# A change to a kernel

A Trainium2 kernel in raw Bass. Each change is traced through the code before it is run; then its result is given, and at the end why.

## The inputs

From the reference program:

~~~python
D_MODEL = 1024
BATCH = 1
SEQ = 128
DEPTH = 1
DEC_BATCH = 1
DEC_SEQ = 512
PAST_LEN = 128
GRID_W = 64
EPS = 1e-6
HY_CH = 512
HY_SHORT = 3
HY_EMB = 33
HY_FILT_HID = 64
HY_MIN_DECAY = math.log(1e-2) / 1.5
HY_MAX_DECAY = math.log(1e-2) / 0.3
GLA_HEADS = 4
GLA_DK = 64
GLA_DV = 128
GLA_KEY = GLA_HEADS * GLA_DK
GLA_VAL = GLA_HEADS * GLA_DV
GLA_RANK = 16
GLA_GATE_NORM = 16.0
GLA_CHUNK = 64
MIX_W = HY_CH + GLA_VAL
IN_COLS = 3 * HY_CH + 2 * GLA_KEY + 2 * GLA_VAL + 2 * GLA_RANK
PEER_HEADS = 8
PEER_NKEYS = 128
PEER_EXPERTS = PEER_NKEYS * PEER_NKEYS
PEER_DQ = 256
PEER_TOPK = 16
PEER_BLOCK = 128
kernel_name = "hyena_gla_peer_diffusion_step"
~~~

The reference program's inputs, by name, type and shape:

~~~text
x_prompt: float32 [1, 128, 1024]
x_sample: float32 [1, 512, 1024]
state_gla: float32 [1, 1, 2, 4, 64, 128]
c: float32 [1, 1024]
c_ctx: float32 [1024]
w_ada: float32 [1, 1024, 6144]
b_ada: float32 [1, 6144]
norm_pre1: float32 [1, 1024]
norm_post1: float32 [1, 1024]
norm_pre2: float32 [1, 1024]
norm_post2: float32 [1, 1024]
w_in: float32 [1, 1024, 3104]
hy_conv_w: float32 [1, 3, 1536]
hy_conv_b: float32 [1, 1536]
hf_w1: float32 [1, 33, 64]
hf_b1: float32 [1, 64]
hf_w2: float32 [1, 64, 64]
hf_b2: float32 [1, 64]
hf_w3: float32 [1, 64, 1024]
hf_freq: float32 [1, 64]
hy_bias: float32 [1, 512]
gla_w2_f: float32 [1, 16, 256]
gla_b_f: float32 [1, 256]
gla_w2_b: float32 [1, 16, 256]
gla_b_b: float32 [1, 256]
gla_norm: float32 [1, 128]
w_out: float32 [1, 1024, 1024]
peer_wq: float32 [1, 1024, 2048]
peer_keys: float32 [1, 8, 2, 128, 128]
peer_u: float32 [1, 16384, 1024]
peer_v: float32 [1, 16384, 1024]
~~~

## The kernel

This version passes the check below. Parts that the changes do not touch are left out, as marked.

~~~python
import math
from contextlib import ExitStack
import numpy as np
import concourse.bass as bass
from concourse import mybir
ALU = mybir.AluOpType
ACT = mybir.ActivationFunctionType
AX_X = mybir.AxisListType.X
F32 = mybir.dt.float32
F32R = mybir.dt.float32r
U32 = mybir.dt.uint32
BF16 = mybir.dt.bfloat16
P = 128
D = 1024
KD = D // P
LP, LS = 128, 512
T = LP + LS
TH = T // 2
NT = T // P
HY = 512
CT = HY // P
SHORT = 3
ROW = 64
EMB, HID = 33, 64
DK, DV, HEADS = 64, 128, 4
RANK = 16
LRB = 32
LRM = LRB + RANK
GATE_NORM = 16.0
EPS = 1e-6
W_V, W_OG, W_QK, W_LR = 2048, 2560, 1536, 3072
PH, NKEYS, TOPK = 8, 128, 16
HP = 2 * PH
HK = PH * TOPK
NBLK = 128
KiB = 1024
NEG = -3.0e38
C_BADA = 0
# ... lines 39 to 42 left out
C_CW = C_POST2 + KD
C_CB = C_CW + SHORT * 3 * CT
C_HB = C_CB + 3 * CT
C_GB = C_HB + CT
C_ALL = C_GB + 4
NADA = 12
ADA_1, ADA_2 = 4, 10
BLK_A = 48
QUADS = [3, 3, 2] * 4
RING = 8
GRP = 4
POOL_QUADS = [sum(QUADS[:b + 1]) - 1 for b in range(len(QUADS))]
MIX_ORDER = [("mix", 0), ("mix", 1), ("mix", 2), ("turn", 0), ("mix", 3), ("turn", 1), ("mix", 4), ("turn", 2),
             ("turn", 3), ("ada", 10), ("turn", 4), ("ada", 11)]
EO = ("Ec", "Oc", "Es", "Os")
FT = LS // 2 // P
KD_1 = 2
KV_ORDER = [(0, "f"), (0, "b"), (1, "f"), (4, "b"), (2, "f"), (3, "b"), (3, "f"), (2, "b")]
def seq_of(tile):
    return 0 if tile == 0 else 1
def bass_hybrid_layer(nc, x, cvec, w_ada, w_in, w_out, w_q, cols, hfcols, hf_w1, hf_w2, hf_w3,
                      gla_w2, gnorm, state, keys_t, u_t, v_tab, zfeat, decay, tab_fwd, tab_inv, tab_p,
                      masks, ident_d, iota_d, out, out_state):
    a_dram = nc.dram_tensor("gelu_scratch", [NBLK, P, T], F32, kind="Internal").ap()
    g_dram = nc.dram_tensor("gate_scratch", [NBLK, P, T], F32, kind="Internal").ap()
    ctx = ExitStack()
    with ctx:
        base = 17 * KiB
        def at(name, kib, shape, dt=F32):
            return nc.alloc_sbuf_tensor_at(name, shape, dt, offset=int(base + kib * KiB))
        def sem(name):
            return ctx.enter_context(nc.semaphore(name))
# ... lines 75 to 106 left out
        la = at("la", 138, [P, 4, T])
        bc = at("bc", 128, [P, 4, T])
        eq = at("eq", 158, [P, 4, T])
        ek = at("ek", 168, [P, 4, T])
        keT = at("keT", 178, [P, NT, 4, 128])
        am = at("am", 138, [P, 2, 2, 512])
        s_cur = at("s_cur", 188, [P, 2, 2, 128])
        spd = at("spd", 20, [P, 2, 4, 2, 2, 128])
        o_sb = at("o_sb", 148, [P, NT, 512])
        osq = at("osq", 146, [P, HEADS, DV])
        lr_sb = at("lr_sb", 178, [LRM, T])
        mix_sb = at("mix_sb", 148, [P, NT, D])
        diag = at("diag", 168, [P, 2, 512])
        sq_scr = at("sq_scr", 172, [P, D])
        h2T = at("h2T", 128, [P, KD, T])
        scores = at("scores", 148, [P, NT, HP, NKEYS])
        keysT = at("keysT", 188, [P, HP, NKEYS])
        qbuf = at("qbuf", 28, [P, 2, T])
        qwhi = at("qwhi", 128, [P, 2, KD, 128], F32R)
        qwlo = at("qwlo", 136, [P, 2, KD, 128], F32R)
        srep = at("srep", 128, [P, NKEYS])
        crep = at("crep", 128.5, [P, 256])
        cand = at("cand", 129.5, [P, PH, 16, 16])
        oneh = at("oneh", 137.5, [P, HK, 16])
        cols_hk = at("cols_hk", 28, [P, 4, T])
        uraw = at("uraw", 80, [P, 4, KD, 128])
        uhi = at("uhi", 96, [P, 2, KD, 128], F32R)
        ulo = at("ulo", 104, [P, 2, KD, 128], F32R)
        aout = at("aout", 112, [P, 4, T])
        eB = at("eB", 122, [P, RING, 128], BF16)
        eA = at("eA", 124, [P, 3, RING, 128], BF16)
        g3col = at("g3col", 130, [P, T])
        iota_b = at("iota_b", 132.5, [P, 128], BF16)
        part = at("part", 133, [P, 2, 128], BF16)
        rest = at("rest", 133.5, [P, 128])
        eBp = at("eBp", 134, [P, 2, 4, 128], BF16)
        jcur = at("jcur", 138, [P, 128])
        gst = at("gst", 139, [P, 2, 128, 64])
        gin = at("gin", 28, [P, 4, T])
        yacc = at("yacc", 38, [P, NT, D])
        whi = [at("whi0", 122, [P, GRP, T], F32R), at("whi1", 58, [P, GRP, T], F32R)]
        wlo = [at("wlo0", 132, [P, GRP, T], F32R), at("wlo1", 68, [P, GRP, T], F32R)]
        vhi = [at("vhi0", 142, [P, GRP, D], F32R), at("vhi1", 78, [P, GRP, D], F32R)]
        vlo = [at("vlo0", 158, [P, GRP, D], F32R), at("vlo1", 94, [P, GRP, D], F32R)]
        vraw = at("vraw", 174, [P, 4, D])
        ain = at("ain", 190, [P, 4, T])
        place = [203 * KiB]
        def small(name, shape, dt=F32):
            n = int(np.prod(shape[1:])) * 4
            t = nc.alloc_sbuf_tensor_at(name, shape, dt, offset=base + place[0])
            place[0] += (n + 31) // 32 * 32
            return t
        ident = small("ident", [P, 128])
        iota = small("iota", [P, 128])
        colv = small("colv", [P, C_ALL])
        mod = small("mod", [P, 6 * KD, 2])
        scale1 = small("scale1", [P, KD, 2])
        scale2 = small("scale2", [P, KD, 2])
        gcol = small("gcol", [P, 2, KD, 2])
        cs = small("cs", [P, KD, 2])
        cin = small("cin", [P, KD, 2])
        stat = small("stat", [P, 4, 24])
        er = small("er", [P, 4, NT])
        ones_m = small("ones_m", [P, 128])
        assert base + place[0] <= 229344, place
        w_lr = at("w_lr", 70, [P, KD, LRM])
        tabp = at("tabp", 199, [P, 4, 128])
        hbend = at("hbend", 201, [P, 4, NT])
        mask = at("mask", 201.25, [P, 2, 128])
        hfc = at("hfc", 202.25, [HID, 3])
        fw1 = at("fw1", 197, [EMB, HID])
        fw2 = at("fw2", 197.5, [HID, HID])
        modrow = at("modrow", 36, [2, 2, 512])
        zf = at("zf", 60, [EMB, T])
        ft = at("ft", 64, [HID, 2, T])
        gw2 = at("gw2", 183, [LRM, 256])
        gnrow = at("gnrow", 202.5, [P, 128])
        st_out = at("st_out", 36, [P, 2, 2, 128])
        sval = at("sval", 28 + 10.5, [P, HP, 16])
        sidx = at("sidx", 128 - 1, [P, HP, 16], U32)
        selw = at("selw", 188, [P, NT, 3, HK])
        work = at("work", 198, [P, 6, HK])
        itopf = at("itopf", 201, [P, HP, 16])
        ps = ctx.enter_context(nc.psum_tensor("ps", [P, 8, 512], F32))
        order = ["fa_p", "fa_s", "ada0", "fb_p", "fb_s", "ada1", "adc0", "ada2"]
        order += [f"fc{t}{d}" for t in range(NT) for d in "fb"]
        order += ["adc1", "ada3", "adc2", "adc3"]
        def spectra(name, f0, f1):
            return [f"{name}{f}{d}" for f in range(f0, f1) for d in (EO if f else "cs")]
        order += spectra("kd", 0, KD_1)
        order += ["tr1_p0", "tr1_p1"] + [f"tr1_{k}" for k in range(KD)]
        order += spectra("kd", KD_1, 1 + FT)
        order += [f"hy{c}{s}" for c in range(3 * CT) for s in "ps"]
        order += [f"v{t}" for t in range(NT)]
        order += [f"zt{t}" for t in range(NT)]
        order += spectra("zd", 0, 1 + FT)
        order += ["lrp", "lrs"]
        order += [f"qk{c}{s}" for c in (0, 1) for s in "ps"]
        order += [f"yi{c}{s}" for c in range(CT) for s in "ps"]
        order += [f"qk{c}{s}" for c in (2, 3) for s in "ps"]
        order += [f"la{j}{s}" for j in range(4) for s in "ps"]
        for i in range(ADA_1, ADA_2):
            order += [f"ada{i}"] + ([f"adc{i - 1}"] if i > ADA_1 else [])
        order += [f"adc{ADA_2 - 1}"]
        order += [f"og{t}" for t in range(NT)]
        order += [f"kT{c}" for c in range(NT)]
        order += [f"kv{c}{d}" for c, d in KV_ORDER]
        for c in range(NT):
            order += [f"at{c}0", f"at{c}1"] + ([f"o{c - 1}"] if c else [])
        order += [f"o{NT - 1}"]
        order += [f"gr0{s}{h}" for s in range(2) for h in range(2)]
        order += ["ot0", "mx00"] + [f"ot{c}" for c in range(1, NT)] + ["mx10"]
        for kind, t in MIX_ORDER[1:]:
            order += {"mix": [f"mx0{t}", f"mx1{t}"], "turn": [f"tr2_{t}0", f"tr2_{t}1"], "ada": [f"ada{t}"]}[kind]
        order += ["adc10", "adc11"]
        for h in range(HP):
            order += [f"q{h}p", f"q{h}s"]
            if h == 0:
                order += [f"gr1{s}{h_}" for s in range(2) for h_ in range(2)]
            else:
                order += [f"sc{h-1}p", f"sc{h-1}s"]
        order += [f"sc{HP-1}p", f"sc{HP-1}s"]
        unit = {u: n for n, u in enumerate(order)}
        assert len(unit) == len(order)
        bank_full = sem("bank_full")
        drained = [sem(f"drained{b}") for b in range(8)]
        def bank(u, a=0, b=512):
            return ps[:, unit[u] % 8, a:b]
        def wait_bank_free(eng, u):
            if unit[u] >= 8:
                eng.wait_ge(drained[unit[u] % 8], unit[u] // 8)
        def wait_unit(eng, u):
            eng.wait_ge(bank_full, unit[u] + 1)
        def drain_of(u):
            return drained[unit[u] % 8]
        def wait_drained(eng, u):
            eng.wait_ge(drained[unit[u] % 8], unit[u] // 8 + 1)
        ld_small = sem("ld_small")
        ld_filt = sem("ld_filt")
        ld_dec = sem("ld_dec")
        ld_x = sem("ld_x")
        ld_tab = sem("ld_tab")
        ld_lr = sem("ld_lr")
        ld_gw = sem("ld_gw")
        ld_state = sem("ld_state")
        ld_xr = sem("ld_xr")
        ld_keys = sem("ld_keys")
        w_landed = [sem(f"w_landed{i}") for i in range(3)]
        const_ready = sem("const_ready")
        w_lr_clear = sem("w_lr_clear")
        cs_ready = sem("cs_ready")
        modrow_ready = sem("modrow_ready")
        f_arg = sem("f_arg")
        f_sin = sem("f_sin")
        kpm_ready = sem("kpm_ready")
        kcs_ready = sem("kcs_ready")
        ssq1 = sem("ssq1")
        ms1 = sem("ms1")
        rt1 = sem("rt1")
        xn_ready = sem("xn_ready")
        z_ready = sem("z_ready")
        hyc1 = sem("hyc1")
        y_ready = sem("y_ready")
        hy_done = sem("hy_done")
        ax_ready = sem("ax_ready")
        ln_done = sem("ln_done")
        hb_ready = sem("hb_ready")
        bc_ready = sem("bc_ready")
        er_ready = sem("er_ready")
        exp_done = sem("exp_done")
        qe_ready = sem("qe_ready")
        am_ready = sem("am_ready")
        am_used = sem("am_used")
        sp_ready = sem("sp_ready")
        spd_zero = sem("spd_zero")
        st_out_ready = sem("st_out_ready")
        o_ssq = sem("o_ssq")
        o_ms = sem("o_ms")
        o_rt = sem("o_rt")
        o_ready = sem("o_ready")
        gate_ready = sem("gate_ready")
        diag_ready = sem("diag_ready")
        mix_ssq = sem("mix_ssq")
        mix_ms = sem("mix_ms")
        mix_rt = sem("mix_rt")
        x1_ready = sem("x1_ready")
        x1_ssq = sem("x1_ssq")
        x1_ms = sem("x1_ms")
        x1_rt = sem("x1_rt")
        xn2_ready = sem("xn2_ready")
        h2_ready = sem("h2_ready")
        h2hi_ready = sem("h2hi_ready")
        h2lo_ready = sem("h2lo_ready")
        qwhi_ready = sem("qwhi_ready")
        qwlo_ready = sem("qwlo_ready")
        st_done = sem("st_done")
        seq_dve = sem("seq_dve")
        seq_act = sem("seq_act")
        loads = []
        loads += [("ada", i) for i in range(ADA_1)] + [("in", 0), ("in", 512), ("in", 1024), ("in", W_V), ("in", W_QK)]
        loads += [("ada", i) for i in range(ADA_1, ADA_2)] + [("in", W_OG), ("out", 0), ("out", 512)]
        loads += [("ada", i) for i in range(ADA_2, NADA)]
        loads += [("q", 512 * i) for i in range(4)]
        wslot = {l: n for n, l in enumerate(loads)}
        def last_unit(l):
            kind, i = l
            if kind == "ada":
                return f"ada{i}"
            if kind == "out":
                return f"mx{i // 512}{NT - 1}"
            if kind == "q":
                return f"q{i // P + 3}s"
            return {0: "hy3s", 512: "hy7s", 1024: "hy11s", W_V: f"v{NT - 1}", W_OG: f"og{NT - 1}", W_QK: "qk3s"}[i]
        def wtile(l):
            return wring[:, wslot[l] % 3]
        def wait_w(eng, l):
            eng.wait_ge(w_landed[wslot[l] % 3], 16 * (wslot[l] // 3 + 1))
        scols = slice(LP, T)
        def seq_cols(s):
            return (0, LP) if s == "p" else (LP, T)
        g_stored = [sem(f"g_stored{b}") for b in range(2)]
        a_stored = [sem(f"a_stored{b}") for b in range(4)]
# ... lines 329 to 360 left out
        NB_BODY_A, NB_BODY_B = 4, len(QUADS)
        IT_A, IT_B = BLK_A // NB_BODY_A, T // P
        BLK_C = BLK_A + IT_B * NB_BODY_B
        BLK_G = NBLK - 2 * GRP
        BLK_L = BLK_C + 7
# ... lines 366 to 368 left out
        def loop(eng, n, body, *more):
            body(0, True, *more)
            with eng.Fori(1, n) as it:
                body(it, False, *more)
        def y_bank(uu):
            return (4 + uu % 5) % 8
        block = ctx.enter_context(nc.Block())
        @block.sync
        def _(sp_):
            def small_load(dst, src, s):
                sp_.dma_start(dst, src).then_inc(s, 16)
# ... lines 380 to 387 left out
            def load_w(l):
                kind, i = l
                n = wslot[l]
                if n >= 3:
                    wait_unit(sp_, last_unit(loads[n - 3]))
                src, c0 = {"ada": (w_ada, 512 * i), "in": (w_in, i), "out": (w_out, i), "q": (w_q, i)}[kind]
                sp_.dma_start(wtile(l), src.rearrange("(k p) n -> p k n", p=P)[:, :, c0:c0 + 512]
                              ).then_inc(w_landed[n % 3], 16)
# ... lines 396 to 427 left out
            def load_u(n, slot):
                sp_.dma_start(uraw[:, slot], u_t[bass.ds(n, 1)].rearrange("o p k e -> p (o k) e")
                              ).then_inc(u_landed[slot], 16)
            def store_a(n, slot):
                sp_.wait_ge(gelu_done, n + 1)
                sp_.dma_start(a_dram[bass.ds(n, 1)].rearrange("o p t -> p (o t)"), aout[:, slot]
                              ).then_inc(a_stored[slot], 16)
# ... lines 435 to 437 left out
            def step_a(it, first, b0, nb, last):
                for b in range(nb):
                    n = it * nb + b + b0
                    store_a(n, b % 4)
                    if not last:
                        sp_.wait_ge(uhi_ready, n + 1)
                        sp_.wait_ge(ulo_ready, n + 1)
                        load_u(n + 4, b % 4)
            loop(sp_, IT_A, lambda it, first: step_a(it, first, 0, NB_BODY_A, False))
            HALF = NB_BODY_B // 2
            def store_g(c, half, part_):
                ii = slice(64 * part_, 64 * part_ + 64)
                sp_.dma_start(g_dram.rearrange("i p (c t) -> c p i t", t=64)[bass.ds(c, 1)]
                              .rearrange("o p i t -> (o p) i t")[:, ii], gst[:, half, ii]).then_inc(g_stored[half], 16)
# ... lines 452 to 506 left out
        def _(pe):
            def rows(t):
                return slice(t * P, (t + 1) * P)
            def transposes(u, pieces):
                wait_bank_free(pe, u)
                for j, a in enumerate(pieces):
                    last = pe.transpose(bank(u, j * P, (j + 1) * P), a, ident[:])
                last.then_inc(bank_full, 1)
            def both(up, us, m, pieces, wait=None):
                wait_bank_free(pe, up)
                wait_bank_free(pe, us)
                n = len(pieces)
                for j, (w, ap, as_) in enumerate(pieces):
                    p_ = pe.matmul(bank(up, 0, LP)[0:m], w, ap, start=(j == 0), stop=(j == n - 1))
                    s_ = pe.matmul(bank(us)[0:m], w, as_, start=(j == 0), stop=(j == n - 1))
                    if j == n - 1:
                        p_.then_inc(bank_full, 1)
                s_.then_inc(bank_full, 1)
            def ada(i):
                u = f"ada{i}"
                wait_w(pe, ("ada", i))
                wait_bank_free(pe, u)
                for k in range(KD):
                    last = pe.matmul(bank(u)[0:2], cs[:, k, :], wtile(("ada", i))[:, k, :], start=(k == 0), stop=(k == KD - 1))
                last.then_inc(bank_full, 1)
            def ada_cols(i):
                u = f"adc{i}"
                pe.wait_ge(modrow_ready, i + 1)
                wait_bank_free(pe, u)
                for c in range(4):
                    last = pe.transpose(bank(u, 2 * c, 2 * c + 2), modrow[:, i % 2, c * P:(c + 1) * P], ident[0:2, 0:2])
                last.then_inc(bank_full, 1)
# ... lines 539 to 584 left out
            for k in range(KD):
                wait_drained(pe, f"tr1_{k}")
            for c in range(3 * CT):
                l = ("in", 512 * (c // 4))
                if c % 4 == 0:
                    wait_w(pe, l)
                both(f"hy{c}p", f"hy{c}s", P,
                     [(wtile(l)[:, k, (c % 4) * P:(c % 4 + 1) * P], hT[:, k, 0:LP], hT[:, k, LP:T]) for k in range(KD)])
            def by_token(name, l):
                wait_w(pe, l)
                for t in range(NT):
                    u = f"{name}{t}"
                    wait_bank_free(pe, u)
                    for k in range(KD):
                        last = pe.matmul(bank(u), hT[:, k, rows(t)], wtile(l)[:, k, :], start=(k == 0), stop=(k == KD - 1))
                    last.then_inc(bank_full, 1)
            by_token("v", ("in", W_V))
            pe.wait_ge(z_ready, CT)
            for t in range(NT):
                n0 = LP + (t - 1) % 2 * 2 * P + (t - 1) // 2
                pos = slice(n0, n0 + 2 * P - 1, 2) if t else rows(0)
                transposes(f"zt{t}", [z[:, c, pos] for c in range(CT)])
            for t in range(NT):
                wait_drained(pe, f"zt{t}")
            spectrum("zd", lambda t: zt[:, t], lambda t: zt[:, t], 0, 1 + FT)
            pe.wait_ge(ld_lr, 16 * 5)
            both("lrp", "lrs", LRM, [(w_lr[:, k, :], hT[:, k, 0:LP], hT[:, k, LP:T]) for k in range(KD)])
            def q_and_k(c):
                both(f"qk{c}p", f"qk{c}s", P,
                     [(wtile(("in", W_QK))[:, k, c * P:(c + 1) * P], hT[:, k, 0:LP], hT[:, k, LP:T]) for k in range(KD)])
            wait_w(pe, ("in", W_QK))
            for c in (0, 1):
                q_and_k(c)
            pe.wait_ge(y_ready, 1 + FT)
            for c in range(CT):
                cc = slice(c * P, (c + 1) * P)
                up, us = f"yi{c}p", f"yi{c}s"
                wait_bank_free(pe, up)
                pe.matmul(bank(up, 0, LP), Yc[:, 0, cc], tabp[:, 2], start=True, stop=False)
                pe.matmul(bank(up, 0, LP), Yn[:, 0, cc], tabp[:, 3], start=False, stop=True).then_inc(bank_full, 1)
                wait_bank_free(pe, us)
                for o in range(2):
                    half = bank(us, o * (LS // 2), (o + 1) * (LS // 2))
                    for f in range(FT):
                        pe.matmul(half, Yc[:, 1 + FT * o + f, cc], tabi[:, f, 0, o], start=(f == 0), stop=False)
                        last = pe.matmul(half, Yn[:, 1 + FT * o + f, cc], tabi[:, f, 1, o], start=False, stop=(f == FT - 1))
                last.then_inc(bank_full, 1)
            for c in (2, 3):
                q_and_k(c)
            pe.wait_ge(ld_gw, 32)
            for u in ("lrp", "lrs"):
                wait_drained(pe, u)
            for j in range(4):
                r = slice(LRB * (j // 2), LRB * (j // 2) + RANK)
                both(f"la{j}p", f"la{j}s", P, [(gw2[r, (j % 2) * P:(j % 2 + 1) * P], lr_sb[r, 0:LP], lr_sb[r, LP:T])])
            for i in range(ADA_1, ADA_2):
                ada(i)
                if i > ADA_1:
                    ada_cols(i - 1)
            ada_cols(ADA_2 - 1)
            by_token("og", ("in", W_OG))
            pe.wait_ge(qe_ready, 1)
            for c in range(NT):
                transposes(f"kT{c}", [ek[:, j, rows(c)] for j in range(4)])
            for c in range(NT):
                wait_drained(pe, f"kT{c}")
            for t in range(NT):
                wait_drained(pe, f"v{t}")
            for c, d in KV_ORDER:
                u = f"kv{c}{d}"
                wait_bank_free(pe, u)
                for kt in range(2):
                    last = pe.matmul(bank(u, kt * 256, kt * 256 + 256), keT[:, c, "fb".index(d) * 2 + kt, :],
                                     v_sb[:, c, kt * 256:kt * 256 + 256], start=True, stop=True)
                last.then_inc(bank_full, 1)
            def chunk_out(c):
                u = f"o{c}"
                pe.wait_ge(am_ready, c + 1)
                if c == 0:
                    pe.wait_ge(sp_ready, 1)
                wait_bank_free(pe, u)
                for kt in range(2):
                    pair = bank(u, 256 * kt, 256 * kt + 256)
                    if c:
                        for j in range(2):
                            pe.matmul(pair, eq[:, 2 * j + kt, rows(c)], spd[:, j, c - 1, kt].rearrange("p x e -> p (x e)"),
                                      start=(j == 0), stop=False, skip_group_check=True)
                    for h in (2 * kt, 2 * kt + 1):
                        hc = slice(h * P, (h + 1) * P)
                        last = pe.matmul(bank(u, h * P, (h + 1) * P), am[:, c % 2, 0, hc], v_sb[:, c, hc],
                                         start=(c == 0), stop=True, skip_group_check=True)
                last.then_inc(bank_full, 1)
            for c in range(NT):
                for x in range(2):
                    u = f"at{c}{x}"
                    r = slice(64 * x, 64 * x + 64)
                    wait_bank_free(pe, u)
                    for q in range(4):
                        last = pe.matmul(bank(u, q * P, (q + 1) * P), ek[r, q, rows(c)], eq[r, q, rows(c)],
                                         start=True, stop=True)
                    last.then_inc(bank_full, 1)
                if c:
                    chunk_out(c - 1)
            chunk_out(NT - 1)
            def gate_rows(g):
                for n in range(4):
                    u = f"gr{g}{n // 2}{n % 2}"
                    pe.wait_ge(diag_ready, 4 * g + n + 1)
                    wait_bank_free(pe, u)
                    pe.matmul(bank(u), ones_m[:], diag[:, n % 2], start=True, stop=True).then_inc(bank_full, 1)
            gate_rows(0)
            def heads_turned(c):
                pe.wait_ge(o_ready, c + 1)
                transposes(f"ot{c}", [o_sb[:, c, h * P:(h + 1) * P] for h in range(HEADS)])
            def mix(t, h):
                u = f"mx{h}{t}"
                wait_drained(pe, f"ot{t}")
                wait_bank_free(pe, u)
                for k in range(KD):
                    last = pe.matmul(bank(u), mixT[:, k, rows(t)], wtile(("out", 512 * h))[:, k, :],
                                     start=(k == 0), stop=(k == KD - 1))
                last.then_inc(bank_full, 1)
            pe.wait_ge(hy_done, 2 * CT)
            for h in range(2):
                wait_w(pe, ("out", 512 * h))
            heads_turned(0)
            mix(0, 0)
            for c in range(1, NT):
                heads_turned(c)
            mix(0, 1)
            for kind, t in MIX_ORDER[1:]:
                if kind == "mix":
                    for h in range(2):
                        mix(t, h)
                elif kind == "ada":
                    ada(t)
                else:
                    pe.wait_ge(xn2_ready, t + 1)
                    for h in range(2):
                        transposes(f"tr2_{t}{h}", [mix_sb[:, t, (4 * h + j) * P:(4 * h + j + 1) * P] for j in range(4)])
            for i in range(ADA_2, NADA):
                ada_cols(i)
            pe.wait_ge(ld_keys, 16)
            def key_scores(h):
                wait_drained(pe, f"q{h}p")
                wait_drained(pe, f"q{h}s")
                wait_bank_free(pe, f"sc{h}p")
                pe.matmul(bank(f"sc{h}p", 0, NKEYS), qbuf[:, h % 2, 0:LP], keysT[:, h, :], start=True, stop=True
                          ).then_inc(bank_full, 1)
                wait_bank_free(pe, f"sc{h}s")
                for t in range(1, NT):
                    last = pe.matmul(bank(f"sc{h}s", (t - 1) * NKEYS, t * NKEYS), qbuf[:, h % 2, rows(t)],
                                     keysT[:, h, :], start=True, stop=True)
                last.then_inc(bank_full, 1)
            def three_parts(ua, ub, whi_, wlo_):
                wait_bank_free(pe, ua)
                wait_bank_free(pe, ub)
                for k in range(KD):
                    for j, (w, h) in enumerate(((whi_, h2hi), (whi_, h2lo), (wlo_, h2hi))):
                        st, en = k == 0 and j == 0, k == KD - 1 and j == 2
                        first = pe.matmul(bank(ua, 0, TH), w[:, k, :], h[:, k, 0:TH], start=st, stop=en)
                        last = pe.matmul(bank(ub, 0, TH), w[:, k, :], h[:, k, TH:T], start=st, stop=en)
                first.then_inc(bank_full, 1)
                last.then_inc(bank_full, 1)
            pe.wait_ge(h2lo_ready, NT)
            for h in range(HP):
                pe.wait_ge(qwhi_ready, h + 1)
                pe.wait_ge(qwlo_ready, h + 1)
                three_parts(f"q{h}p", f"q{h}s", qwhi[:, h % 2], qwlo[:, h % 2])
                if h == 0:
                    gate_rows(1)
                else:
                    key_scores(h - 1)
            key_scores(HP - 1)
            for b in range(8):
                pe.wait_ge(drained[b], len([u for u in order if unit[u] % 8 == b]))
            def first_products(n, b, first, beside=None):
                pe.wait_ge(uhi_ready, n + 1)
                pe.wait_ge(ulo_ready, n + 1)
                if not (first and b < 2):
                    pe.wait_ge(gelu_done, n - 1)
                hb = 2 * (b % 2)
                for k in range(KD):
                    parts = ((uhi, h2hi), (uhi, h2lo), (ulo, h2hi))
                    for j, (w, h) in enumerate(parts):
                        st, en = k == 0 and j == 0, k == KD - 1 and j == 2
                        for a in range(2):
                            last = pe.matmul(ps[:, hb + a, 0:TH], w[:, b % 2, k, :], h[:, k, a * TH:(a + 1) * TH], start=st, stop=en)
                    if k == KD - 1:
                        last.then_inc(h_full, 1)
                    if beside:
                        beside(k)
            def step_a(it, first):
                for b in range(NB_BODY_A):
                    first_products(it * NB_BODY_A + b, b, first)
            def slots_to_rows(t):
                if t >= NT:
                    return
                pe.wait_ge(sel_ready, t + 1)
                if t >= 2:
                    pe.wait_ge(cl_drained, t - 1)
                for j in range(3):
                    last = pe.transpose(ps[:, 6 + t % 2, j * P:(j + 1) * P], selw[:, t, j, :], ident[:])
                last.then_inc(cl_full, 1)
            loop(pe, IT_A - 1, step_a)
            for n in range(BLK_A - 4, BLK_A):
                first_products(n, n % 4, False, slots_to_rows if n == BLK_A - 1 else None)
            def step_b(it, first):
                for b in range(NB_BODY_B):
                    q0, nq = 4 * sum(QUADS[:b]), 4 * QUADS[b]
                    def gate_matrices(k):
                        for q in range(q0 + nq * k // KD, q0 + nq * (k + 1) // KD):
                            tok = it * P + q
                            quad = q // 4
                            if q % 4 == 0 and not (first and quad < 4):
                                pe.wait_ge(gate_staged, it * 32 + quad - 3)
                            pe.wait_ge(onehot_ready, tok + 1)
                            if quad in POOL_QUADS:
                                pe.wait_ge(onehot_j_ready, (it * len(POOL_QUADS) + POOL_QUADS.index(quad)) * 4 + q % 4 + 1)
                            o_ = ps[:, 4 + quad % 4, (q % 4) * P:(q % 4 + 1) * P]
                            row = eBp[:, b % 2, q % 4] if quad in POOL_QUADS else eB[:, q % RING]
                            for j in range(3):
                                last = pe.matmul(o_, row, eA[:, j, q % RING], start=(j == 0), stop=(j == 2))
                            last.then_inc(onehot_used, 1)
                    first_products(it * NB_BODY_B + b + BLK_A, b, False, gate_matrices)
            loop(pe, IT_B, step_b)
            with pe.Fori(0, (NBLK - BLK_C) // 4) as it:
                for b in range(4):
                    first_products(it * 4 + b + BLK_C, b, False)
            pe.wait_ge(gate_staged, T // 4)
            def step_2(it, first):
                for g in range(2):
                    pe.wait_ge(whi_ready, it * 2 * GRP + (g + 1) * GRP)
                    pe.wait_ge(wlo_ready, it * 2 * GRP + (g + 1) * GRP)
                    pe.wait_ge(vhi_ready, it * 2 * GRP + (g + 1) * GRP)
                    pe.wait_ge(vlo_ready, it * 2 * GRP + (g + 1) * GRP)
                    for u in range(2 * NT):
                        t, h = u // 2, u % 2
                        uu = g * 2 * NT + u
                        if not (first and uu < 5):
# ... lines 825 to 833 left out
        PI = 3.1415925
        MAGIC = 12582912.0
# ... lines 836 to 838 left out
            def seq(ins):
                chain[0] += 1
                ins.then_inc(seq_dve, 1)
                dve.wait_ge(seq_dve, chain[0])
            def rsqrt_mean(row, n, width, ms, rt, parts=1):
                v = stat[:, row, 0:n]
                if parts == 2:
                    seq(dve.tensor_tensor(v, v, stat[:, row, n:2 * n], ALU.add))
                dve.tensor_scalar(v, v, 1.0 / width, EPS, ALU.mult, ALU.add).then_inc(ms, 1)
                dve.wait_ge(rt, 1)
                seq(dve.reciprocal(v, v))
# ... lines 850 to 865 left out
            def modulation(i):
                u = f"adc{i}"
                wait_unit(dve, u)
                seq_pair = bank(u, 0, 8).rearrange("p (c s) -> p c s", s=2)
                dve.tensor_tensor(mod[:, 4 * i:4 * i + 4, :], seq_pair,
                                  colv[:, C_BADA + 4 * i:C_BADA + 4 * i + 4].unsqueeze(2).broadcast_to([P, 4, 2]),
                                  ALU.add).then_inc(drain_of(u), 1)
                wait_drained(dve, u)
# ... lines 874 to 893 left out
            def modulated(dst, c, g):
                seq(dve.scalar_tensor_tensor(dst[:], mod[:, c:c + KD, :], 1.0,
                                             colv[:, g:g + KD].unsqueeze(2).broadcast_to([P, KD, 2]), ALU.add, ALU.mult))
# ... lines 897 to 1033 left out
            def er_of(r, j, c):
                return er[r, 2 * j:2 * j + 2, c].unsqueeze(2).broadcast_to([r.stop - r.start, 2, P])
            dve.wait_ge(spd_zero, 1)
            def before_chunk(j, c):
                for h in range(2):
                    r = slice(64 * h, 64 * h + 64)
                    last = dve.tensor_tensor(spd[r, j, c - 1, :, h], s_cur[r, j], er_of(r, j, c), ALU.mult)
                return last
# ... lines 1042 to 1101 left out
            def wait_gate_rows(g):
                for n in range(4):
                    wait_drained(dve, f"gr{g}{n // 2}{n % 2}")
# ... lines 1105 to 1107 left out
            def rsqrt_of(v, ms, rt, n):
                dve.tensor_scalar(v, v, 1.0 / D, EPS, ALU.mult, ALU.add).then_inc(ms, 1)
                dve.wait_ge(rt, n)
                seq(dve.reciprocal(v, v))
            def mixed(t):
                dve.wait_ge(mix_ssq, t + 1)
                v = stat[:, 2, t:t + 1]
                seq(dve.tensor_tensor(v, stat[:, 2, 8 + 2 * t:9 + 2 * t], stat[:, 2, 9 + 2 * t:10 + 2 * t], ALU.add))
                rsqrt_of(v, mix_ms, mix_rt, t + 1)
                seq(dve.scalar_tensor_tensor(mix_sb[:, t], mix_sb[:, t], v, g1row[:, seq_of(t)], ALU.mult, ALU.mult))
                dve.tensor_tensor(x_sb[:, t], x_sb[:, t], mix_sb[:, t], ALU.add).then_inc(x1_ready, 1)
                dve.wait_ge(x1_ssq, t + 1)
                v = stat[:, 3, t:t + 1]
                rsqrt_of(v, x1_ms, x1_rt, t + 1)
                dve.tensor_scalar(mix_sb[:, t], x_sb[:, t], v, None, ALU.mult).then_inc(xn2_ready, 1)
            def turned(t):
                s = seq_of(t)
                for h in range(2):
                    u = f"tr2_{t}{h}"
                    wait_unit(dve, u)
                    for j in range(4):
                        k = 4 * h + j
                        last = dve.tensor_scalar(h2T[:, k, t * P:(t + 1) * P], bank(u, j * P, (j + 1) * P), scale2[:, k, s:s + 1],
                                                 mod[:, 3 * KD + k, s:s + 1], ALU.mult, ALU.add)
                    last.then_inc(drain_of(u), 1)
# ... lines 1133 to 1225 left out
            def split_weights(it, b, first):
                n = it * 2 * GRP + b
                s = b % 4
                dve.wait_ge(a_landed[s], it * 32 + 16 * (b // 4 + 1))
                dve.wait_ge(g_landed[s], it * 32 + 16 * (b // 4 + 1))
                dve.tensor_tensor(ain[:, s], ain[:, s], gin[:, s], ALU.mult).then_inc(w_ready, 1)
                dve.wait_ge(whi_ready, n + 1)
                dve.tensor_tensor(wlo[b // GRP][:, b % GRP], ain[:, s], whi[b // GRP][:, b % GRP].bitcast(F32),
                                  ALU.subtract).then_inc(wlo_ready, 1)
# ... lines 1235 to 1248 left out
            def finish(t):
                dve.wait_ge(y_ssq, t + 1)
                v = stat[:, 0, t:t + 1]
                rsqrt_of(v, y_ms, y_rt, t + 1)
                seq(dve.scalar_tensor_tensor(yacc[:, t], yacc[:, t], v, g2row[:, seq_of(t)], ALU.mult, ALU.mult))
                dve.tensor_tensor(yacc[:, t], yacc[:, t], x_sb[:, t], ALU.add).then_inc(y_fin, 1)
            for b in range(GRP):
                split_weights(0, b, True)
            dve.wait_ge(h_full, NBLK)
            def step_2(it, first, last):
                for b in range(GRP, 2 * GRP):
                    split_weights(it, b, first)
                add_up(it, 0, first=first)
                if not last:
                    for b in range(GRP):
                        split_weights(it + 1, b, False)
                add_up(it, 1, last)
            step_2(0, True, False)
            with dve.Fori(1, IT_2 - 1) as it:
                step_2(it, False, False)
            step_2(IT_2 - 1, False, True)
        @block.scalar
        def _(act):
            chain = [0]
            def seq(ins):
                chain[0] += 1
                ins.then_inc(seq_act, 1)
                act.wait_ge(seq_act, chain[0])
            def move(u, dst, src=None, func=ACT.Copy, **kw):
                wait_unit(act, u)
                act.activation(dst, bank(u) if src is None else src, func, **kw).then_inc(drain_of(u), 1)
            def mod_row(i):
                if i >= 2:
                    wait_unit(act, f"adc{i - 2}")
                move(f"ada{i}", modrow[:, i % 2], bank(f"ada{i}")[0:2])
                wait_drained(act, f"ada{i}")
                act.sem_inc(modrow_ready, 1)
            act.wait_ge(ld_small, 16 * 3)
            act.activation(cs[:], cin[:], ACT.Silu).then_inc(cs_ready, 1)
            for layer in range(2):
                act.wait_ge(f_arg, layer + 1)
                act.activation(fh[:, layer], ft[:, 0], ACT.Sin).then_inc(f_sin, 1)
                mod_row(layer)
            mod_row(2)
            act.wait_ge(ld_x, 16)
            for t in range(NT):
                if t:
                    act.wait_ge(ssq1, t)
                act.activation(Kscr[:], x_sb[:, t], ACT.Square,
                               accum_out=stat[:, 0, t:t + 1]).then_inc(ssq1, 1)
            act.wait_ge(ms1, 1)
            act.activation(stat[:, 0, 0:NT], stat[:, 0, 0:NT], ACT.Sqrt).then_inc(rt1, 1)
            for i in range(3, ADA_1):
                mod_row(i)
            for j, d in enumerate("cs"):
                move(f"kd0{d}", Kcs[:, 0, j])
            for f in range(1, 1 + FT):
                for j, d in enumerate(EO):
                    move(f"kd{f}{d}", kraw[:, f - 1, j])
            for c in range(3 * CT):
                dst = (x0, x1, z)[c // CT]
                if c == CT:
                    act.wait_ge(kcs_ready, FT)
                for s in "ps":
                    u = f"hy{c}{s}"
                    c0, c1 = seq_cols(s)
                    wait_unit(act, u)
                    act.activation(dst[:, c % CT, c0:c1], bank(u, 0, c1 - c0), ACT.Identity,
                                   bias=colv[:, C_CB + c:C_CB + c + 1],
                                   scale=colv[:, C_CW + 3 * CT + c:C_CW + 3 * CT + c + 1]).then_inc(hyc1, 1)
            for t in range(NT):
                move(f"v{t}", v_sb[:, t])
            for t in range(NT):
                move(f"zt{t}", zt[:, t])
            for f in range(1, 1 + FT):
                for j, d in enumerate("cs"):
                    move(f"zd{f}E{d}", eraw[:, f - 1, j])
            act.wait_ge(y_ready, 1 + FT)
            for s in "ps":
                c0, c1 = seq_cols(s)
                u = f"lr{s}"
                move(u, lr_sb[:, c0:c1], bank(u, 0, c1 - c0)[0:LRM])
            for c in range(4):
                for s in "ps":
                    c0, c1 = seq_cols(s)
                    u = f"qk{c}{s}"
                    move(u, qk[:, c, c0:c1], bank(u, 0, c1 - c0), scale=DK ** -0.5 if c < 2 else 1.0)
            act.wait_ge(hy_done, 2 * CT)
            act.wait_ge(ax_ready, 1)
            seq(act.activation(eq[:], eq[:], ACT.Exp, scale=-1.0))
            act.activation(eq[:], eq[:], ACT.Ln, bias=1.0).then_inc(ln_done, 1)
            for i in range(4, 7):
                mod_row(i)
            act.wait_ge(hb_ready, 1)
            act.activation(er[:], hbend[:], ACT.Exp, scale=1 / GATE_NORM).then_inc(er_ready, 1)
            act.wait_ge(bc_ready, 1)
            act.activation(ek[:], bc[:], ACT.Exp, scale=-1 / GATE_NORM)
            act.activation(eq[:], bc[:], ACT.Exp, scale=1 / GATE_NORM).then_inc(exp_done, 1)
            for i in range(7, ADA_2):
                mod_row(i)
            for t in range(NT):
                move(f"og{t}", og_sb[:, t], func=ACT.Silu)
            for c in range(NT):
                move(f"kT{c}", keT[:, c].rearrange("p j n -> p (j n)"))
            for c in range(NT):
                wait_unit(act, f"o{c}")
                for h in range(HEADS):
                    act.activation(osq[:, h], bank(f"o{c}", h * DV, (h + 1) * DV), ACT.Square,
                                   accum_out=stat[:, 1, 4 * c + h:4 * c + h + 1]).then_inc(o_ssq, 1)
                    act.wait_ge(o_ssq, 4 * c + h + 1)
                move(f"o{c}", o_sb[:, c])
            act.wait_ge(o_ms, 1)
            act.activation(stat[:, 1, 0:NT * HEADS], stat[:, 1, 0:NT * HEADS], ACT.Sqrt).then_inc(o_rt, 1)
            def gate_rows(g):
                for n in range(4):
                    s, h = n // 2, n % 2
                    move(f"gr{g}{s}{h}", (g1row, g2row)[g][:, s, h * 512:(h + 1) * 512])
            gate_rows(0)
            for c in range(NT):
                move(f"ot{c}", mixT[:, CT:KD, c * P:(c + 1) * P], bank(f"ot{c}").rearrange("p (h t) -> p h t", t=P))
            def mixed(t):
                for h in range(2):
                    u = f"mx{h}{t}"
                    wait_unit(act, u)
                    seq(act.activation(sq_scr[:, 0:512], bank(u), ACT.Square, accum_out=stat[:, 2, 8 + 2 * t + h:9 + 2 * t + h]))
                    act.activation(mix_sb[:, t, h * 512:(h + 1) * 512], bank(u), ACT.Copy).then_inc(drain_of(u), 1)
                    wait_drained(act, u)
                act.sem_inc(mix_ssq, 1)
                act.wait_ge(mix_ms, t + 1)
                act.activation(stat[:, 2, t:t + 1], stat[:, 2, t:t + 1], ACT.Sqrt).then_inc(mix_rt, 1)
                act.wait_ge(x1_ready, t + 1)
                act.activation(sq_scr[:], x_sb[:, t], ACT.Square, accum_out=stat[:, 3, t:t + 1]).then_inc(x1_ssq, 1)
                act.wait_ge(x1_ms, t + 1)
                act.activation(stat[:, 3, t:t + 1], stat[:, 3, t:t + 1], ACT.Sqrt).then_inc(x1_rt, 1)
            def turned(t):
                for h in range(2):
                    wait_drained(act, f"tr2_{t}{h}")
                act.activation(h2hi[:, :, t * P:(t + 1) * P], h2T[:, :, t * P:(t + 1) * P], ACT.Copy).then_inc(h2hi_ready, 1)
            for kind, t in MIX_ORDER:
                if kind == "ada":
                    if t == ADA_2:
                        act.wait_ge(stored, 16)
                    mod_row(t)
                else:
                    (mixed if kind == "mix" else turned)(t)
            def split_q(h):
                l = ("q", 512 * (h // 4))
                if h % 4 == 0:
                    wait_w(act, l)
                if h >= 2:
                    wait_unit(act, f"q{h - 2}s")
                act.activation(qwhi[:, h % 2], wtile(l)[:, :, (h % 4) * P:(h % 4 + 1) * P], ACT.Copy).then_inc(qwhi_ready, 1)
            act.wait_ge(h2lo_ready, NT)
            split_q(0)
            for h in range(HP):
                if h + 1 < HP:
                    split_q(h + 1)
                if h >= 2:
                    wait_unit(act, f"sc{h - 2}s")
                for a, s in enumerate("ps"):
                    u = f"q{h}{s}"
                    move(u, qbuf[:, h % 2, a * TH:(a + 1) * TH], bank(u, 0, TH))
                if h == 0:
                    gate_rows(1)
            def split_u(n, b, first):
                act.wait_ge(u_landed[b % 4], n_round(n, b))
                if not (first and b < 2):
                    act.wait_ge(h_full, n - 1)
                    act.wait_ge(ulo_ready, n - 1)
                act.activation(uhi[:, b % 2], uraw[:, b % 4], ACT.Copy).then_inc(uhi_ready, 1)
            def n_round(n, b):
                return (n - b % 4) * 4 + 16
            def gelu(n, b, first):
                act.wait_ge(h_full, n + 1)
                if not first:
                    act.wait_ge(a_stored[b % 4], (n - b % 4) * 4)
                hb = 2 * (b % 2)
                act.activation(aout[:, b % 4].rearrange("p (a t) -> p a t", a=2), ps[:, hb:hb + 2, 0:TH],
                               ACT.Gelu_apprx_tanh).then_inc(gelu_done, 1)
            split_u(0, 0, True)
            def pair(n, b, first, first_split):
                split_u(n + 1, b + 1, first_split)
                gelu(n, b, first)
            def stage(it, b, first):
                for quad in range(sum(QUADS[:b]), sum(QUADS[:b + 1])):
                    act.wait_ge(onehot_used, it * 128 + 4 * (quad + 1))
                    half, off = quad // 16, (quad % 16) * 4
                    if quad % 16 == 0 and not first:
                        act.wait_ge(g_stored[half], it * 32)
                    act.activation(gst[:, half, :, off:off + 4], ps[:, 4 + quad % 4, :].rearrange("p (q i) -> p i q", q=4),
                                   ACT.Copy).then_inc(gate_staged, 1)
            for b in range(NB_BODY_A):
                pair(b, b, True, b == 0)
            with act.Fori(1, IT_A - 1) as it:
                for b in range(NB_BODY_A):
                    pair(it * NB_BODY_A + b, b, False, False)
            for n in range(BLK_A - 4, BLK_A):
                if n == BLK_A - 2:
                    act.wait_ge(topk_exp_in, 1)
                    act.activation(selw[:, :, 2], selw[:, :, 2], ACT.Exp).then_inc(topk_exp, 1)
                pair(n, n % 4, False, False)
            def step_b(it, first):
                for b in range(NB_BODY_B):
                    n = it * NB_BODY_B + b + BLK_A
                    split_u(n + 1, b + 1, False)
                    stage(it, b, first)
                    gelu(n, b, False)
            loop(act, IT_B, step_b)
            def high_parts(it, b, first):
                n = it * 2 * GRP + b
                g, s = b // GRP, b % 4
                if not first:
                    act.wait_ge(y_full, it * 4 * NT - 2 * NT * (2 - g) + 2 * NT)
                act.wait_ge(v_landed[s], it * 32 + 16 * (b // 4 + 1))
                act.activation(vhi[g][:, b % GRP], vraw[:, s], ACT.Copy).then_inc(vhi_ready, 1)
                act.wait_ge(w_ready, n + 1)
                act.activation(whi[g][:, b % GRP], ain[:, s], ACT.Copy).then_inc(whi_ready, 1)
            for n in range(BLK_C, NBLK):
                if n + 1 < NBLK:
                    split_u(n + 1, (n + 1) % 4, False)
                gelu(n, n % 4, False)
                if BLK_G <= n < BLK_G + GRP:
                    high_parts(0, n - BLK_G, True)
            for b in range(GRP, 2 * GRP):
                high_parts(0, b, True)
            with act.Fori(1, IT_2) as it:
                for b in range(2 * GRP):
                    high_parts(it, b, False)
            act.wait_ge(vlo_ready, NBLK)
            for t in range(NT):
                act.wait_ge(y_added, IT_2 * 4 * NT - 2 * NT + 2 * (t + 1))
# ... lines 1480 to 1512 left out
            def split_u(n, b, first):
                pool.wait_ge(uhi_ready, n + 1)
                if not (first and b < 2):
                    pool.wait_ge(h_full, n - 1)
                pool.tensor_tensor(ulo[:, b % 2], uraw[:, b % 4], uhi[:, b % 2].bitcast(F32), ALU.subtract).then_inc(ulo_ready, 1)
            def step_u(it, first):
                for b in range(4):
                    split_u(it * 4 + b, b, first)
            loop(pool, BLK_A // 4, step_u)
            split_u(BLK_A, 0, False)
            def step_b(it, first):
                for b in range(NB_BODY_B):
                    if b == 0:
                        pool.wait_ge(jcur_ready, it + 1)
                    if not (first and b < 2):
                        pool.wait_ge(onehot_used, it * P + 4 * (sum(QUADS[:b - 1]) if b else -QUADS[-1]))
                    split_u(it * NB_BODY_B + b + BLK_A + 1, (b + 1) % 4, False)
                    for q in range(4):
                        col = 4 * POOL_QUADS[b] + q
                        pool.tensor_scalar(eBp[:, b % 2, q], iota_b[:], jcur[:, col:col + 1], None, ALU.is_equal
                                           ).then_inc(onehot_j_ready, 1)
# ... lines 1534 to 1536 left out
            def split_v(it, b):
                g = b // GRP
                pool.wait_ge(vhi_ready, it * 2 * GRP + b + 1)
                pool.tensor_tensor(vlo[g][:, b % GRP], vraw[:, b % 4], vhi[g][:, b % GRP].bitcast(F32), ALU.subtract
                                   ).then_inc(vlo_ready, 1)
# ... lines 1542 to 1552 left out
def shape_constants():
# ... lines 1554 to 1568 left out
    def tables(L):
        ang = np.pi * np.outer(np.arange(L), 2 * np.arange(L) + 1) / (2 * L)
        return np.cos(ang), np.sin(ang)
    C, S = tables(LS)
# ... lines 1573 to 1577 left out
    C, S = tables(LP)
# ... lines 1579 to 1584 left out
def kernel(**inputs):
# ... lines 1586 to 1588 left out
    def columns(v):
        return v.reshape(-1, P).T
# ... lines 1591 to 1611 left out
    for name, v in data.items():
        arrays[f"in_{name}"] = np.ascontiguousarray(v)
        args.append(nc.dram_tensor(f"in_{name}", v.shape, F32, kind="ExternalInput").ap())
    outs = [("out_x", [T, D]), ("out_state", [1, 1, 2, HEADS, DK, DV])]
    for name, shape in outs:
        args.append(nc.dram_tensor(name, shape, F32, kind="ExternalOutput").ap())
# ... lines 1618 to 1621 left out
def build(nc, args):
    args[-1] = args[-1].rearrange("b l q h d e -> (b l) q h d e")
    bass_hybrid_layer(nc, *args)
~~~

## The check

Each version is built for the chip and then run in the instruction-level simulator with its race detector on. The run must end, and the outputs must be finite and agree with the reference within bounds. A version can fail by a data race, a semaphore race, a deadlock, NaN or inf, wrong values, a read of memory that it has not written, or a refusal by the build. The simulator fills memory that was never written with NaN and refuses most reads of bytes that still belong to an earlier tile. The race detector takes semaphore waits and drains, with what follows from them, as order. Queue order serves between TensorE's matmuls and transposes, except in the row-tile case below; on another engine it does not order a compute instruction's write after an earlier compute instruction's read, whatever the distance. It also counts as data races, when nothing orders them, two engines on one PSUM bank and 32-partition quadrant, reads included; two matmuls from different row tiles of one tiling mode into one bank and quadrant; and two Pool instructions in which different Q7 cores both read or both write the same 16 partitions, the cores being counted from each operand's start partition. A wait on an engine's compute instruction covers its earlier compute instructions. Most reads of SBUF or PSUM bytes last written under another tensor's name are refused, padding included.

## Change 1, to the kernel above

~~~diff
--- before.py
+++ after.py
@@ -214,8 +214,8 @@
         for c in range(NT):
             order += [f"at{c}0", f"at{c}1"] + ([f"o{c - 1}"] if c else [])
         order += [f"o{NT - 1}"]
-        order += [f"gr0{s}{h}" for s in range(2) for h in range(2)]
-        order += ["ot0", "mx00"] + [f"ot{c}" for c in range(1, NT)] + ["mx10"]
+        order += ["ot0", "ot1", "mx00"] + [f"ot{c}" for c in range(2, NT)]
+        order += [f"gr0{s}{h}" for s in range(2) for h in range(2)] + ["mx10"]
         for kind, t in MIX_ORDER[1:]:
             order += {"mix": [f"mx0{t}", f"mx1{t}"], "turn": [f"tr2_{t}0", f"tr2_{t}1"], "ada": [f"ada{t}"]}[kind]
         order += ["adc10", "adc11"]
@@ -692,7 +692,6 @@
                     pe.wait_ge(diag_ready, 4 * g + n + 1)
                     wait_bank_free(pe, u)
                     pe.matmul(bank(u), ones_m[:], diag[:, n % 2], start=True, stop=True).then_inc(bank_full, 1)
-            gate_rows(0)
             def heads_turned(c):
                 pe.wait_ge(o_ready, c + 1)
                 transposes(f"ot{c}", [o_sb[:, c, h * P:(h + 1) * P] for h in range(HEADS)])
@@ -707,10 +706,12 @@
             pe.wait_ge(hy_done, 2 * CT)
             for h in range(2):
                 wait_w(pe, ("out", 512 * h))
-            heads_turned(0)
+            for c in range(2):
+                heads_turned(c)
             mix(0, 0)
-            for c in range(1, NT):
+            for c in range(2, NT):
                 heads_turned(c)
+            gate_rows(0)
             mix(0, 1)
             for kind, t in MIX_ORDER[1:]:
                 if kind == "mix":
@@ -1363,9 +1364,9 @@
                 for n in range(4):
                     s, h = n // 2, n % 2
                     move(f"gr{g}{s}{h}", (g1row, g2row)[g][:, s, h * 512:(h + 1) * 512])
-            gate_rows(0)
             for c in range(NT):
                 move(f"ot{c}", mixT[:, CT:KD, c * P:(c + 1) * P], bank(f"ot{c}").rearrange("p (h t) -> p h t", t=P))
+            gate_rows(0)
             def mixed(t):
                 for h in range(2):
                     u = f"mx{h}{t}"
~~~

### Trace

1. The hunks in order.
- `order`: ot0, ot1, mx00, ot2, ot3, ot4, the four gr0 units, mx10. This touches bank numbers, `bank_full` targets and `drained` targets.
- PE: `gate_rows(0)` is removed before `heads_turned`.
- PE: ot0 and ot1 are issued, then `mix(0, 0)`, ot2 to ot4, `gate_rows(0)`, `mix(0, 1)`.
- ACT: the five ot moves come before `gate_rows(0)`; these write mixT and then g1row.
- The DVE code is untouched.

2. Count. The old list has 4+1+1+4+1 = 11 units and the new one has 2+1+3+4+1 = 11. Every later unit keeps its number. PE issues in exactly the new order, so `bank_full` still counts units correctly.

3. Banks. Let a be the number of ot0: ot1 is a+1, mx00 a+2, ot2 to ot4 a+3 to a+5, gr a+6 to a+9, mx10 a+10, mx01 a+11. The third gr (a+8) needs ot0 drained and the fourth (a+9) needs ot1; ACT moves those first. Unit mx10 needs mx00 drained. ACT `mixed(0)` drains mx00 at h=0 before its `wait_unit` on mx10, so there is no cycle. Unit mx01 needs ot2, mx11 ot3, mx02 ot4, and mx12 the first gr; all are drained before `mixed(0)`. The last trips keep their old numbers.

4. Does `mix(0, 0)` read mixT too early? `wait_drained(pe, f"ot{t}")` asks for ot0's own round of its bank, which only ACT's move of ot0 supplies. Later mixes wait for their own ot unit. That read is ordered.

5. Does mix_sb overwrite o_sb early? o_sb is 148 to 158 KiB and mix_sb starts at 148. ACT writes mix_sb in `mixed(0)`, after it has moved all five ot units, each behind `wait_unit`; the transposes are complete by then.

6. Does a later gr matmul find diag overwritten? diag is 168 to 172 KiB, mix_sb ends at 168 and sq_scr starts at 172. Neither neighbour touches it. ek did use 168 to 178, but the at units that read ek precede all of this.

7. Weights and `hy_done`: ("out", 0) and ("out", 512) wait for the last units of ada8 and ada9, which finished long before. Putting these waits ahead of the gr units adds no dependence on gr in the printed lines. The g1row readers are behind `wait_drained` in `wait_gate_rows`, by unit name.

8. The diagonals. PE reads `diag[:, n % 2]` behind `diag_ready, 4 * g + n + 1`. There are four diagonals and two slots. The passing code must hold the write for n=2 until PE has read n=0, and n=3 until n=1, by a wait on a gr0 unit or its drain. That wait is in `gate_diagonals`, whose lines are left out.

9. What does that wait now need? Before, gr000 came right after o4 and did not need `o_ready`. Now PE reaches gr000 only after `heads_turned(4)`, with `pe.wait_ge(o_ready, c + 1)` up to 5. ACT likewise takes the ot moves before gr.

10. Who raises `o_ready`, and when relative to the diagonals? DVE is the engine of `rsqrt_mean` and of the gating, but the calls lie in the omitted part. If DVE runs the four diagonals before the head outputs, it stops at n=2 awaiting gr000. PE awaits `o_ready`, which DVE would raise only later: a closed cycle at ot0. If DVE finishes the head outputs first, every wait resolves.

11. Indirect evidence on the order. The old PE and ACT streams both put gr ahead of the first `o_ready` consumer. The old sequence ot0, mx00, ot1 makes PE wait for ACT's drain of ot0 before starting ot1. That sequence helps when ot1's input is still being produced, meaning `o_ready` rises step by step after the gr units. With outputs first, all five would be ready while PE stood at gr. This favours diagonals first. The diag region also becomes free once the last at unit has been read, before the o4 statistics finish. The evidence is an inference, since the call is unseen.

12. Other engines' waits. ACT raises `o_rt` before both the moved and unmoved blocks, so DVE's reciprocal for the heads is not held by ACT's swap. Between Tensor instructions the new neighbours use different banks, and each has its own `wait_bank_free`.

13. Weighing. Numbering, bank reuse, mixT, o_sb and mix_sb all close. The one exposed place is the two-slot diag handshake against `o_ready`. With diagonals first on DVE it stops on every schedule, before any wrong value could appear. The forecast is a deadlock, held with moderate confidence because the DVE call order is not printed. If it passes instead, the riskiest access is the late gr read of diag, closed by `diag_ready`.

Verdict before the run: it deadlocks (chance of passing: 40 in 100).

### Result

The version passed the check.

## Why change 1 passed

A near version deadlocked:

~~~text
DeadlockException: Deadlock detected!
simulate(): machine quiescent with 18 timeline(s) still parked — deadlock:
  Core 0: ACT waits for PE, PE waits for ACT.
  The program has branches, so an instruction said to be still to come may never run.
  Core 0: ACT is stuck at I-14542 (Activation, kernel.py:1279): bank_full (Sem100) is 166 and must be >= 167. PE I-1955 (Matmult, kernel.py
~~~

From that version to this one:

~~~diff
--- before.py
+++ after.py
@@ -215,5 +215,5 @@
             order += [f"at{c}0", f"at{c}1"] + ([f"o{c - 1}"] if c else [])
         order += [f"o{NT - 1}"]
-        order += ["ot0", "mx00"] + [f"ot{c}" for c in range(1, NT)]
+        order += ["ot0", "ot1", "mx00"] + [f"ot{c}" for c in range(2, NT)]
         order += [f"gr0{s}{h}" for s in range(2) for h in range(2)] + ["mx10"]
         for kind, t in MIX_ORDER[1:]:
@@ -707,7 +707,8 @@
             for h in range(2):
                 wait_w(pe, ("out", 512 * h))
-            heads_turned(0)
+            for c in range(2):
+                heads_turned(c)
             mix(0, 0)
-            for c in range(1, NT):
+            for c in range(2, NT):
                 heads_turned(c)
             gate_rows(0)
~~~

The tightest place is the bank reuse by the last gate-row unit. Counting `order` gives ot0 = 157, ot1 = 158, mx00 = 159, ot2 to ot4 = 160 to 162, the four gr0 units = 163 to 166, and mx10 = 167. Unit 166 uses bank 6, so `wait_bank_free` needs unit 158 drained. That unit is ot1, which ACT moves before `gate_rows(0)`. mx00 now shares bank 7 with mx10. In `mixed(0)`, ACT drains mx00 at h=0 before it waits for mx10 at h=1.

In the near version mx00 was unit 158 and ot1 was 159. The last gate row, unit 166, then waited for mx00's drain. ACT gives that drain only in `mixed(0)`, after its own `gate_rows(0)`, whose fourth move waits for `bank_full` >= 167. The message shows exactly this: `bank_full` is 166 and must be >= 167, with PE and ACT waiting on each other.

The deciding rule comes from the code: unit n may start only when unit n-8 has been drained, and ACT drains in its own program order. The simulator pass settles nothing about the chip.

The trace in hindsight. The forecast was wrong. Step 3 tested the real risk and got it right: "the fourth (a+9) needs ot1; ACT moves those first". Its bank numbers and the slot claim of step 7 recount correctly.

The error is in step 11, carried into step 13. Step 9 reads the new issue order correctly. Step 10 posed two DVE orders as conditions, and step 11 chose "diagonals first" from the old PE and ACT sequence. That sequence is legal with either DVE order, so it was no evidence. The remark that ot0, mx00, ot1 helps when `o_ready` rises gradually concerns overlap, not where the diagonals stand. Step 13 then called the stop certain "on every schedule" within that assumption. The printed lines close no such cycle: they show only `pe.wait_ge(o_ready, c + 1)` and `pe.wait_ge(diag_ready, 4 * g + n + 1)`, and each printed bank wait resolves.

The near run also counts against the assumed cycle: with all ot units ahead of the gate rows, it reached `bank_full` 166, which includes three gate rows.

To carry over. When units in a rotating eight-bank order are moved, number them, find the unit eight earlier for each, and check that the draining engine reaches that drain before it waits for the new unit. A cycle that needs an unprinted issue order is not a finding.
